# A change to a kernel

A Trainium2 kernel in Tile. Each change is traced through the code before it is run; then its result is given, and at the end why.

## The inputs

From the reference program:

~~~python
D_MODEL = 1024
BATCH = 1
SEQ = 1024
DEPTH = 1
DEC_BATCH = 8
DEC_SEQ = 1
PAST_LEN = 1024
PAGE_SIZE = 128
HEAD_DIM = 64
N_HEADS_A = D_MODEL // 128
N_KV_A = N_HEADS_A // 4
GROUP_A = N_HEADS_A // N_KV_A
CMP_BLK = 32
CMP_STRIDE = 16
SLC_BLK = 64
N_SEL = 16
WINDOW = 512
Q_BLOCK = 128
C_CONV = D_MODEL // 2
CONV_W = 31
N_MEM = 256
N_HEADS_M = 4
D_FF = ((8 * D_MODEL // 3 + 127) // 128) * 128
FFN_CONV_W = 3
ROPE_THETA = 500000.0
ROPE_DIM = HEAD_DIM // 4
EPS = 1e-6
BIG = 1e9
N_ROW_COMP = 4
Q_A_COLS = N_HEADS_A * HEAD_DIM
KV_A_COLS = 3 * 2 * N_KV_A * HEAD_DIM
GATE_A_COLS = 3 * N_HEADS_A
GLU_COLS = 2 * C_CONV
Q_M_COLS = N_HEADS_M * HEAD_DIM
MERGE_COLS = 3 * D_MODEL
IN_COLS = Q_A_COLS + KV_A_COLS + GATE_A_COLS + GLU_COLS + Q_M_COLS + MERGE_COLS
kernel_name = 'nsa_conformer_memory_hybrid_step'
~~~

The reference program's inputs, by name, type and shape:

~~~text
x_prompt: float32 [1, 1024, 1024]
x_sample: float32 [8, 1, 1024]
cache_nsa: float32 [1, 80, 128, 4, 2, 64]
cache_win: float32 [1, 8, 512, 2, 2, 64]
cache_conv: float32 [1, 8, 30, 512]
cache_ffn: float32 [1, 8, 2, 2816]
cache_mem: float32 [1, 8, 256, 2, 4, 64]
page_table: int32 [8, 8]
mem_prompt: float32 [1, 256, 1024]
norm_attn: float32 [1, 1024]
w_in: float32 [1, 1024, 5656]
q_norm: float32 [1, 64]
k_norm: float32 [1, 3, 64]
cmp_pe: float32 [1, 2, 32, 64]
w_cmp: float32 [1, 2, 32, 64, 64]
w_o_nsa: float32 [1, 512, 1024]
conv_w: float32 [1, 31, 512]
conv_b: float32 [1, 512]
conv_ln_g: float32 [1, 512]
conv_ln_b: float32 [1, 512]
w_o_conv: float32 [1, 512, 1024]
norm_mem: float32 [1, 1024]
w_mem_kv: float32 [1, 1024, 512]
mq_norm: float32 [1, 64]
mk_norm: float32 [1, 64]
w_o_mem: float32 [1, 256, 1024]
w_out: float32 [1, 1024, 1024]
norm_ffn: float32 [1, 1024]
w_ffn_up: float32 [1, 1024, 5632]
ffn_conv_w: float32 [1, 3, 2816]
ffn_conv_b: float32 [1, 2816]
w_ffn_down: float32 [1, 2816, 1024]
~~~

## The kernel

This version passes the check below. Parts that the changes do not touch are left out, as marked.

~~~python
import math
from contextlib import ExitStack
import concourse.bass as bass
import concourse.tile as tile
from concourse import mybir
F = mybir.dt.float32
R = mybir.dt.float32r
I32 = mybir.dt.int32
AF = mybir.ActivationFunctionType
OP = mybir.AluOpType
AX = mybir.AxisListType
PSUM = bass.MemoryType.PSUM
DRAM = bass.MemoryType.DRAM
T = 1032
TS = 1024
NB = 8
TW = 344
TH = 516
# ... lines 19 to 25 left out
for _n, _w in (("na", 8), ("nf", 8), ("nm", 8), ("qg", 1), ("kc", 1), ("ks", 1), ("kw", 1), ("mq", 1), ("mk", 1),
               ("cb", 4), ("lg", 4), ("lb", 4), ("fb", 22), ("cw", 4 * 31), ("fw", 22 * 3), ("pm", 1), ("vd", 1), ("hm", 1), ("hs", 1)):
    VEC[_n] = _off
# ... lines 29 to 34 left out
    pass
class Plan:
    LAT = {("PE", "ACT"): 200, ("PE", "DVE"): 290, ("ACT", "DVE"): 150, ("ACT", "PE"): 280, ("DVE", "PE"): 260,
           ("DVE", "ACT"): 180, ("POOL", "PE"): 240, ("ACT", "ACT"): 150, ("DVE", "DVE"): 125, ("POOL", "POOL"): 100,
# ... lines 39 to 45 stand in the diff
    def box(self, x):
        t, ap, off = x.tensor, x.ap, x.offset
        if bass.MemoryType.DRAM in str(x.space):
            return t.name, (0, 1, off, off + 1 + sum((n - 1) * abs(s) for s, n in ap)), None
        if t.name not in self.at:
            return t.name, (0, 128, 0, 512), None
        s0 = ap[0][0]
        start, end = self.at[t.name]
        p, f = off // s0, start + off % s0
        return "sbuf", (p, p + ap[0][1], f, f + 1 + sum((n - 1) * abs(s) for s, n in ap[1:])), (start, end, t.name)
    def touch(self, o, name, box, tile, write):
        t = tile if tile else (box[2], box[3], name)
        for part in range(t[0] // 512, (t[1] - 1) // 512 + 1):
            l = self.acc.setdefault((name, part), [])
            for b, q, w, u in l:
                if (write or w) and q is not o:
# ... lines 62 to 65 left out
                    if hit:
                        o.deps[q] = o.deps.get(q, False) or (w and not write)
# ... lines 68 to 71 left out
            l.append((box, o, write, t))
    def record(self, eng, method, f, a, k):
        o = Op()
        o.eng, o.fn, o.n, o.opt = eng, (lambda: f(*a, **k)), self.count, self.opt
        o.prio = self.count if self.prio is None else self.prio
        self.count += 1
        o.deps = {}
        outs = [a[0] if a else k["out"]]
        if "accum_out" in k:
            outs.append(k["accum_out"])
        if method == "tensor_tensor_reduce":
            outs.append(a[7])
        ins = [x for x in list(a[1:7]) + [v for n, v in k.items() if n not in ("out", "accum_out")] if self.is_ap(x)]
        if "in_offset" in k:
            ins.append(k["in_offset"].ap)
        for x in ins:
            self.touch(o, *self.box(x), False)
        for x in outs:
            self.touch(o, *self.box(x), True)
        if eng == "PE":
            self.touch(o, "group " + a[0].tensor.name, (0, 1, 0, 1), None, k.get("start", True))
# ... lines 93 to 102 stand in the diff
    @staticmethod
    def cost(eng, method, a, k, outs, ins):
        def size(x):
            return math.prod(x.shape[1:])
        n = max([size(x) for x in outs + ins if Plan.is_ap(x) and bass.MemoryType.DRAM not in str(x.space)] or [0])
        psum = any(bass.MemoryType.PSUM in str(x.space) for x in ins)
# ... lines 109 to 115 stand in the diff
            return max(107.0, c), min(0.0, c - 107.0)
        if eng == "ACT":
            return 0.8333 * n + (50.0 if psum else 92.0) + 95.0 * aps + (93.0 if "accum_out" in k else 0.0), 0
        if eng == "POOL":
# ... lines 120 to 172 stand in the diff
    def __getattr__(self, method):
        f = getattr(self._e, method)
        if not self._p.on:
            return f
        return lambda *a, **k: self._p.record(self._n, method, f, a, k)
class Arena:
    def __init__(self, nc, words, table):
        self.nc, self.table, self.live, self.count, self.at, self.twin = nc, table, {}, 0, {}, {}
        self.base = -(-nc.sbuf_base // 32) * 32
        nc.alloc_sbuf_tensor("slab", [128, words], F)
    def tensor(self, name, shape, dtype, word):
        self.count += 1
        x = self.nc.alloc_sbuf_tensor_at(f"{name}_{self.count}", list(shape), dtype, offset=self.base + 4 * word).ap()
        self.at[x.tensor.name] = (word, word + math.prod(shape[1:]))
        return x
    def plain(self, x):
        if x.tensor.name not in self.twin:
            self.twin[x.tensor.name] = self.tensor("plain", x.shape, F, self.at[x.tensor.name][0])
        return self.twin[x.tensor.name]
class Scope:
    def __init__(self, arena, name):
        self.arena, self.name, self.tiles, self.turn = arena, name, {}, {}
        self.at, self.end = arena.table[name]
        self.start = self.at
        for n, x in arena.live.items():
            assert self.end <= x.start or x.end <= self.start, (name, n)
        arena.live[name] = self
    def tile(self, shape, dtype, name, bufs=1):
        l = self.tiles.setdefault(name, [])
        i = self.turn.get(name, -1) + 1
        self.turn[name] = i
        if i < bufs:
            n = math.prod(shape[1:])
            s = self.at
            self.at += -(-n // 8) * 8
            assert self.at <= self.end, (self.name, self.at - self.start)
            x = self.arena.tensor(name, shape, dtype, s)
            l.append(x)
        return l[i % min(bufs, len(l))]
    def close(self):
        del self.arena.live[self.name]
class Banks:
# ... lines 215 to 217 left out
    def use(self, **names):
        self.names = {k: [self.all[i] for i in v] for k, v in names.items()}
    def __call__(self, name):
        i = self.turn.get(name, -1) + 1
# ... lines 222 to 233 left out
E0, LL = ('a', 'vp'), 'pp'
# ... lines 235 to 244 left out
WORDS = 53200
# ... lines 246 to 248 left out
LAY = {"cp": (0, 1496), "rp": (1496, 6616), "rw": (6616, 8152), "fs": (6616, 8152), "xb": (28792, 37048), "xt": (8152, 24664),
       "x4": (24664, 28792), "wp": (24664, 28792), "x2": (37048, 45304), "us": (45304, 47904), "wx": (47904, 52512),
       "v1": (52512, 53200), "fa": (37048, 42216), "g0a": (8152, 16408), "g0b": (28792, 37048), "g1a": (16408, 28792),
       "g1b": (50464, 52528), "ga": (43240, 45304), "acc": (37048, 43240), "acc0": (45824, 47904), "ra": (45304, 45824),
       "rb": (52528, 53200), "hpool": (8152, 25784), "yp": (8152, 24664),
       **{n: (25784 + a, 25784 + a + b) for n, (a, b) in _REL.items()}}
B4 = {'S': (4, 5, 6), 'PT': (2, 3, 1), 'PV': (7,), 'pj': (0,)}
# ... lines 256 to 262 stand in the diff
    dp = top.enter_context(tc.tile_pool(name="dp", bufs=1, space=DRAM))
    plan = Plan()
    arena = Arena(nc, WORDS, LAY)
    plan.at = arena.at
    bank = Banks(top.enter_context(tc.tile_pool(name="psum", bufs=1, space=PSUM)))
    bank.use(pj=(0, 1), tr=(2, 3), S=(4, 5), nn=(6,), sm=(7,))
    cp, rp, rw = [Scope(arena, n) for n in ("cp", "rp", "rw")]
    act, vec, pool, pe, sp = [Engine(plan, n, e) for n, e in (("ACT", nc.scalar), ("DVE", nc.vector), ("POOL", nc.gpsimd),
# ... lines 271 to 273 left out
    plan.on = True
    def table(name):
        plan.table("ACT", lambda: tc.keep_in_program_order(nc.scalar.preload_act_table_set(name)))
    def hi(e, out, in_, scale=None):
        if e == "a":
            act.activation(out, in_, AF.Copy, scale=1.0 if scale is None else scale)
        elif e == "p":
            pool.tensor_scalar(out, in_, 1.0 if scale is None else scale, 0.0, op0=OP.mult, op1=OP.add)
        elif scale is None:
            vec.tensor_copy(out, in_)
        else:
# ... lines 285 to 290 stand in the diff
    ident = cp.tile([128, 128], F, name="ident")
    vt = cp.tile([128, NVEC], F, name="vt")
    ones_f = cp.tile([128, 128], F, name="ones_f")
    bd_f = cp.tile([128, 128], F, name="bd_f")
# ... lines 295 to 302 left out
    def V(n, i=0):
        return vt[:, VEC[n] + i:VEC[n] + i + 1]
    specs = []
    def add_chunk(ap, n):
        ids = []
        for k0 in range(0, n, 4):
            m = min(4, n - k0)
            ids.append((len(specs), k0, m))
            specs.append((ap[:, k0:k0 + m], m))
        return ids
    LEAD = 3
    ws = {"dma": 0, "split": 0, "engines": E0, "lead": LEAD}
    wt_tiles, w_tiles = {}, {}
    def w_dma(i):
        ap, n = specs[i]
        t = rw.tile([128, 4, 128], F, name="wt", bufs=3)
        keep = plan.prio
        if plan.opt:
            plan.prio = ws.get("prio", 5e5)
        sp.dma_start(t[:, :n], ap)
        plan.prio = keep
        wt_tiles[i] = t
    def w_split(i):
        keep = plan.prio
        if plan.opt:
            plan.prio = ws.get("prio", 5e5)
# ... lines 329 to 336 left out
        plan.prio = keep
    def w_get(i):
# ... lines 339 to 344 left out
        while ws["dma"] < min(ws["split"] + 3, len(specs)):
            w_dma(ws["dma"])
            ws["dma"] += 1
        assert ws["split"] - i <= 5
        return w_tiles[i]
    def mm3(ps, wh, wl, xh, xl, start, stop, **k):
        pe.matmul(ps, wh, xh, start=start, stop=False, **k)
        pe.matmul(ps, wh, xl, start=False, stop=False, **k)
        pe.matmul(ps, wl, xh, start=False, stop=stop, **k)
    def unit(ids, ps, X, ks):
        c, nth = 0.0, 0
        for (i, k0, n) in ids:
# ... lines 357 to 360 left out
            for k in mine:
                xh, xl = X(k)
                mm3(ps, wh[:, k - k0], wl[:, k - k0], xh, xl, k == ks[0], k == ks[-1])
                c += 3 * (ps.shape[-1] / 2.4 + 3)
# ... lines 365 to 370 left out
    def rstd(ss, c, y0, ty, n):
        p = ss.shape[0]
        act.activation(y0, ss, AF.Ln, scale=c, bias=EPS)
        act.activation(y0, y0, AF.Exp, scale=-0.5)
        vec.scalar_tensor_tensor(ty, ss, EPS / c, y0, OP.add, OP.mult)
        vec.scalar_tensor_tensor(ty, ty, -0.5 * c, y0, OP.mult, OP.mult)
        vec.scalar_tensor_tensor(ty, ty, 1.5, y0, OP.add, OP.mult)
    hpool, ap_, xp_ = Scope(arena, "hpool"), Scope(arena, "ap"), Scope(arena, "x0")
    H = [(hpool.tile([128, 8, TW], R, name=f"hh{t}"), hpool.tile([128, 8, TW], R, name=f"hl{t}")) for t in range(3)]
    smp = hpool.tile([128, 10, NB], F, name="smp")
    qD = dp.tile([4, 128, T], F, name="qD")
# ... lines 382 to 393 stand in the diff
    order = ["a0", "a1", "mem0", "mem1", "mem2", "mem3", "a2", "b0", "b1", "b2", "a3", "b3", "qm0", "qm1", "q0", "q1", "q2", "q3", "kv2", "kv4", "kv0", "kv1", "kv3", "kv5"] + ["gm%d" % m for m in range(24)]
    def src(n):
        s = n.rstrip("0123456789")
        m = int(n[len(s):])
# ... lines 398 to 410 left out
    def load_n(t):
        x = xp_.tile([128, 3, 1024], F, name="xn", bufs=2)
        for i, (o, n) in enumerate(tiles[:3 if t < 3 else 2]):
# ... lines 414 to 423 left out
    def head_norm1(z, n, dim=128):
# ... lines 425 to 428 left out
        hi("p", sh[:dim, :n], sq[:dim, :n])
        lo("p", sl[:dim, :n], sq[:dim, :n], sh[:dim, :n])
        return sh, sl
    def head_norm2(z, n, shl, gain, out, dim=128):
# ... lines 433 to 436 left out
        ty = ap_.tile([128, TW], F, name="ty", bufs=2)
# ... lines 438 to 464 left out
    omT = bp.tile([128, 2, T], F, name="omT")
# ... lines 466 to 488 left out
    G = gp.tile([128, 4, 30 + T], F, name="G")
    CV = [gp.tile([128, T], F, name="CV")] + [G[:, c, 30:30 + T] for c in range(3)]
# ... lines 491 to 494 left out
    def conv(c):
        plan.opt, plan.prio = True, 8e5 + c
        acc = CV[c][:, 0:TS]
# ... lines 498 to 506 left out
        plan.opt, plan.prio = False, None
# ... lines 508 to 582 left out
    def flush():
        while later:
            later.pop(0)()
    def project(names, touter=False):
        seq = [(n, t) for t in range(3) for n in names] if touter else [(n, t) for n in names for t in range(3)]
# ... lines 588 to 618 left out
        ps = bank("pj")
# ... lines 620 to 634 left out
    def mem_attention():
# ... lines 636 to 658 left out
        def scores(h, ip):
            S = bank("S")
# ... lines 661 to 693 left out
        seq = [(h, ip) for h in range(4) for ip in range(4)]
        scores(*seq[0])
        yield 450.0
        for n, (h, ip) in enumerate(seq):
# ... lines 698 to 701 left out
            if n + 1 < len(seq):
                scores(*seq[n + 1])
                yield 450.0
            yield from values(h, ip)
    def conv_norm():
        sp.dma_start(d.o_convs, cst)
        for t in range(3):
            ss = bank("nn")
            for c in range(4):
                z = CV[c][:, tok(t)]
                sh = ap_.tile([128, TW], R, name="sqh", bufs=3)
                sl = ap_.tile([128, TW], R, name="sql", bufs=3)
                hi("a", sh, z)
                lo(LL[c % 2], sl, z, sh)
                pe.matmul(ss[:, :TW], ones, sh, start=(c == 0), stop=False)
                pe.matmul(ss[:, :TW], ones, sl, start=False, stop=(c == 3))
            for c in range(4):
                z = CV[c][:, tok(t)]
                vec.scalar_tensor_tensor(z, ss[:, :TW], -1.0 / 512, z, OP.mult, OP.add)
            ss = bank("nn")
            for c in range(4):
                sh, sl = head_norm1(CV[c][:, tok(t)], TW)
# ... lines 724 to 726 left out
            ty = ap_.tile([128, TW], F, name="ty", bufs=2)
            rstd(ss[:, :TW], 1.0 / 512, y0, ty, TW)
            for c in range(4):
                z = CV[c][:, tok(t)]
# ... lines 731 to 737 stand in the diff
        ap_.close()
    sc = {}
    KCF = VCF = None
    kcb = cp.tile([64, 4], F, name="kcb")
    idx = hpool.tile([128, NB], I32, name="idx")
    def page_index():
        p1 = bp.tile([128, NB], I32, name="pt1")
        sp.dma_start(p1, d.pt)
        vec.tensor_scalar(idx, p1, 16.0, V("pm"), op0=OP.mult, op1=OP.add)
    def gather(out, src_, b):
        pool.indirect_dma_start(out=out.rearrange("p r c -> p (r c)"), out_offset=None, in_=src_, in_offset=bass.IndirectOffsetOnAxis(ap=idx[:, b:b + 1], axis=0))
    def compress():
        kp = Scope(arena, "kc")
        wch, wcl, rtp = [], [], []
        for c in range(2):
# ... lines 753 to 756 left out
            hi("p", h, w)
            lo("p", l, w, h)
            wch.append(h)
            wcl.append(l)
            rf = kp.tile([128, TS], F, name="rf", bufs=1)
            sp.dma_start(rf, kvD[4 + c, :, 0:TS])
            rtp.append((kp.tile([128, 8, 256], R, name=f"rth{c}"), kp.tile([128, 8, 256], R, name=f"rtl{c}")))
            for par in range(2):
                for g in range(2):
                    i_ = rf[g * 64:(g + 1) * 64].rearrange("p (n l r) -> p n l r", l=8, r=2)[:, :, :, par]
                    hh, ll = (rtp[c][x][par * 64:(par + 1) * 64, :, g * 64:(g + 1) * 64].rearrange("p l n -> p n l") for x in range(2))
                    hi("a", hh, i_)
                    z = kp.tile([128, 64, 8], F, name="rfz", bufs=1)
                    act.activation(z[par * 64:(par + 1) * 64], i_, AF.Copy)
                    lo("v", ll, z[par * 64:(par + 1) * 64], hh)
            pq = kp.tile([128, 8, 2], F, name="pq", bufs=2)
            sp.dma_start(pq, d.pe[c])
            hi("p", rtp[c][0][:, :, 128:130], pq)
            lo("p", rtp[c][1][:, :, 128:130], pq, rtp[c][0][:, :, 128:130])
        raw = {}
        def load(b):
            r = kp.tile([128, 8, 256], F, name="raw", bufs=2)
# ... lines 779 to 827 left out
    def decode_prep():
# ... lines 829 to 881 left out
        for i in range(4):
# ... lines 883 to 885 left out
            s1 = kp.tile([64, 288], R, name="ks1", bufs=2)
# ... lines 887 to 893 left out
            ty = kp.tile([64, 288], F, name="kty", bufs=2)
# ... lines 895 to 901 left out
        vec.tensor_tensor(KCF, KCF, sw, op=OP.add)
# ... lines 903 to 928 left out
        S = bank("S")
# ... lines 930 to 978 left out
    def decode():
# ... lines 980 to 987 left out
        raw = {}
# ... lines 989 to 1014 left out
        S = [bank("S"), bank("S"),
             bank("nn")]
        Sm = bank("sm")
        for b in range(NB):
            rs, rw, rm = raw.pop((0, b))
            for n, src_ in enumerate((rs[:, 0:4], rs[:, 4:8], rw, rm.rearrange("p c n -> p (c n)"))):
                kh = kp.tile([128, 512], R, name="kth", bufs=TB)
                kl = kp.tile([128, 512], R, name="ktl", bufs=TB)
                if n < 2:
# ... lines 1024 to 1026 left out
                    src_ = tr
# ... lines 1028 to 1062 left out
        P = kp.tile([128, 12, NB, 16], R, name="dP")
# ... lines 1064 to 1086 left out
        for b in range(NB):
            rs, rw, rm = raw.pop((1, b))
            vS = kp.tile([128, 12, 2, 128], R, name="vS", bufs=VB)
            vM = kp.tile([128, 2, 2, 256], R, name="vM", bufs=VB)
            for i_, o in ((rs, vS[:, 0:8]), (rw.rearrange("p (t c) -> p t c", c=128), vS[:, 8:12]), (rm, vM)):
                hi(VH, o[:, :, 0], i_)
                lo(VL, o[:, :, 1], i_, o[:, :, 0])
            load_next()
            pv = bank("S")
            for t in range(12):
                pe.matmul(pv[0:16, 0:256], P[:, t, b], vS[:, t].rearrange("p x e -> p (x e)"), start=(t == 0), stop=False)
# ... lines 1098 to 1105 left out
            act.activation(zs, pv[0:16, 0:256].rearrange("p (x e) -> p x e", x=2), AF.Copy)
            act.activation(zm, pm[0:8].rearrange("p (x c e) -> p x c e", x=2, c=2), AF.Copy)
# ... lines 1108 to 1113 left out
        os_ = oS.rearrange("p b h -> p (b h)")
        vec.tensor_tensor(os_, os_, oB[:, 0:64], op=OP.add)
        i_ = oB[:, 64:128].rearrange("p (b c h) -> p b c h", c=2, h=4)
# ... lines 1117 to 1123 stand in the diff
        page_index()
        plan.opt, plan.prio = True, 9e5
        for b in range(NB):
            sp.dma_start(d.o_wins[b, 0:511], d.cw[b, 1:512])
        for m in range(GM1):
            gates(m)
        plan.opt, plan.prio = False, None
# ... lines 1131 to 1134 left out
        kcp = sc["kcp"] = Scope(arena, "kcp")
# ... lines 1136 to 1140 left out
    ws["engines"] = ("a", "v")
# ... lines 1142 to 1145 left out
    bp.close()
    oD = dp.tile([4, 128, T], F, name="oD")
    q4 = Scope(arena, "q4")
# ... lines 1149 to 1156 left out
    bank.use(**B4)
# ... lines 1158 to 1200 left out
    def unit4(g, i, hp, br):
# ... lines 1202 to 1205 left out
        P = q4.tile([128, 2, 1024 if br == "s" else 704], F, name="P" + br, bufs=2)
        st = q4.tile([128, 24], F, name="st", bufs=6)
        h = 4 * g + 2 * hp
        late = plan.prio
        plan.prio = late - AH
        for hh in range(2):
            q = qs[:, hh, i * 128:(i + 1) * 128]
            pieces = [(0, n)] if n <= 512 else [(0, n - 512), (n - 512, 512)]
            for x, (c, m) in enumerate(pieces):
                S = bank("S")
# ... lines 1216 to 1226 left out
        if br == "w":
            S = bank("S")
# ... lines 1229 to 1236 left out
        ns = 2 if br == "s" else 4
# ... lines 1238 to 1247 left out
        plan.prio = late
# ... lines 1249 to 1254 left out
        for x, grp in enumerate(groups):
# ... lines 1256 to 1274 left out
            for y, kt in enumerate(grp):
                v = VCP[:, g] if kt == "c" else VN[g, bi][:, k0 // 128 + kt]
                first = br == "w" and x == 0 and y == 0
# ... lines 1278 to 1289 left out
    plan.opt, plan.prio = True, 9e5
    ws["engines"] = W4
    ws["prio"] = FP
    for m in range(GM1, 24):
        gates(m)
    plan.opt, plan.prio = False, None
# ... lines 1296 to 1299 left out
    for c in range(4):
# ... lines 1301 to 1303 left out
        sp.dma_start(oD[c, :, TS:T], oz[:, c])
# ... lines 1305 to 1308 left out
    p0 = plan.count + 1000.0
    for n, (g, i, hp, br) in enumerate(keys4):
        if (i, br) == (ORD[3], "w"):
            plan.prio = p0 + n + BP
            if hp == 0:
                build_q(g, 1)
            elif g == 0:
                build_q(1, 0)
        if (g, i, hp, br) == (1, ORD[0], 0, "w"):
            plan.prio = p0 + n - 6.0
            build_k(1, 1)
            build_k(1, 0)
        plan.prio = p0 + n
        unit4(g, i, hp, br)
    plan.prio = None
    q4.close()
    e1, ep = Scope(arena, "e1"), Scope(arena, "ep")
    table("sigmoid_and_others")
# ... lines 1327 to 1334 stand in the diff
            for t in range(3):
                sg = ep.tile([128, TW], F, name="sg5", bufs=2)
                act.activation(sg, f[:, tok(t)], AF.Sigmoid)
                vec.tensor_tensor(f[:, tok(t)], f[:, tok(t)], sg, op=OP.mult)
        hi("a", X[0], f)
        lo("v", X[1], f, X[0])
    ep.close()
    ws["engines"] = ("p", "v")
    ws.pop("prio")
    hpool.close()
    bank.use(pj=(0, 1, 2, 3, 4, 5), ss=(6, 7))
    yp, gp5 = Scope(arena, "yp"), Scope(arena, "gp5")
# ... lines 1347 to 1349 left out
    branches = ((1, oC, 0, range(0, 4)), (2, oM, 4, range(4, 6)), (0, oN, 6, range(6, 10)))
# ... lines 1351 to 1357 left out
    for n, (m, (br, X, k0, ks)) in enumerate(seq5):
        if n + 1 < len(seq5):
            gate_load(seq5[n + 1][0], seq5[n + 1][1][0])
        g = gq.pop((m, br))
        act.activation(g, g, AF.Sigmoid)
        for t in range(3):
            ps = pj()
            drain(unit(wo_ids[m], ps[:, :TW], lambda k: (X[0][:, k - k0, tok(t)], X[1][:, k - k0, tok(t)]), ks))
# ... lines 1366 to 1369 left out
            else:
# ... lines 1371 to 1374 left out
                if br == 0:
                    hi("a", Y[0][:, m, tok(t)], yf)
                    lo("v", Y[1][:, m, tok(t)], yf, Y[0][:, m, tok(t)])
    gp5.close()
    e1.close()
    xs, wp, xb, us, wx, v1 = [Scope(arena, n) for n in ("x2", "wp", "xb", "us", "wx", "v1")]
    X2 = [xs.tile([128, 8, TH], F, name=f"x2{h}") for h in range(2)]
    for h in range(2):
        for q in range(2):
            sp.dma_start(X2[h][:, 4 * q:4 * q + 4], d.xT[h, :, 4 * q:4 * q + 4])
    table("natural_log_exp_and_others")
# ... lines 1386 to 1403 stand in the diff
        del defer[:]
        for f in old:
            f()
    norm0 = []
    for h in range(2):
        ss = [bank("ss") for x in range(2)]
        for m in range(8):
            for x in range(2):
                ps = pj()
                cols = slice(h * TH + x * TP_, h * TH + (x + 1) * TP_)
                drain(unit(wout_ids[h][m], ps[:, :TP_], lambda k: (Y[0][:, k, cols], Y[1][:, k, cols]), range(8)))
                run_defer()
                z = X2[h][:, m, pieces[x]]
                vec.tensor_tensor(z, z, ps[:, :TP_], op=OP.add)
                sq = wp.tile([128, TP_], F, name="sq_", bufs=3)
                sh = wp.tile([128, TP_], R, name="sqh_", bufs=3)
                sl = wp.tile([128, TP_], R, name="sql_", bufs=3)
                act.activation(sq, z, AF.Square)
                hi("p", sh, sq)
                lo("v", sl, sq, sh)
                def sums(m=m, ss=ss[x], sh=sh, sl=sl):
# ... lines 1425 to 1431 stand in the diff
        if h == 0:
# ... lines 1433 to 1458 stand in the diff
        if u[0] == "d":
            c0, nc_ = dgroups[u[1]]
            t = rawt[n % 2][:, :nc_ * 256].rearrange("p (c m) -> p c m", m=256)
            sp.dma_start(t, d.wdn[u[2]][:, c0:c0 + nc_])
# ... lines 1463 to 1466 left out
        for i in range(2):
            t = rawt[(2 * n + i) % 4].rearrange("p (c m) -> p c m", m=128)
            sp.dma_start(t, d.wup[(22 if u[0] == "v" else 0) + 2 * u[1] + i])
# ... lines 1470 to 1489 stand in the diff
            add(r[0, 1], r[0, 1], r[0, 0], OP.subtract)
        src_ = {"1": r[0, 0], "2": r[0, 1], "6": r[0, 0], "5": s1, "3": r[0, 1], "7": r[1, 0], "4": r[1, 1]}[p]
        if units[n][0] == "d":
            i = wst["slot"]
            wst["slot"] += 1
            i, q = i // 2, i % 2 * 2
        else:
            i, q = wst["slot"] // 2, 0
            wst["slot"] += 2
# ... lines 1499 to 1506 stand in the diff
        while wst["prep"] < min(j + lead + 1, len(seq)):
            w_prep(wst["prep"])
            wst["prep"] += 1
        wh, wl = w_tiles.pop(("s", j))
        k = wh.shape[1]
        if p == "1":
            bk[n] = {b: [bank(b) for _ in range(2)] for b in "ABC"}
        ps = bk[n][{"1": "A", "6": "A", "7": "A", "4": "A", "5": "B", "3": "B", "2": "C"}[p]]
# ... lines 1515 to 1521 left out
    bank.use(A=(0, 1, 2, 3), B=(4, 5), C=(6, 7))
    fs = Scope(arena, "fs")
    FS = fs.tile([128, 22, NB, 3], F, name="FS")
# ... lines 1525 to 1531 stand in the diff
        a = fa.tile([128, T], F, name="ua", bufs=4)
        w = [V("fw", c * 3 + k) for k in range(3)]
        vec.tensor_scalar(a[:, 0:TS], u[:, 2:2 + TS], w[2], V("fb", c), op0=OP.mult, op1=OP.add)
        vec.scalar_tensor_tensor(a[:, 0:TS], u[:, 1:1 + TS], w[1], a[:, 0:TS], OP.mult, OP.add)
        vec.scalar_tensor_tensor(a[:, 0:TS], u[:, 0:TS], w[0], a[:, 0:TS], OP.mult, OP.add)
        vec.tensor_copy(FS[:, c, :, 2], u[:, 2 + TS:2 + T])
        vec.tensor_copy(UO[:, c], u[:, TS:TS + 2])
        s3 = fs.tile([128, NB, 3], F, name="s3", bufs=2)
        wv = vt[:, VEC["fw"] + c * 3:VEC["fw"] + c * 3 + 3]
        vec.tensor_tensor(s3, FS[:, c], wv[:, None, :].to_broadcast([128, NB, 3]), op=OP.mult)
        vec.tensor_reduce(a[:, TS:T], s3, AX.X, OP.add)
        vec.tensor_scalar(a[:, TS:T], a[:, TS:T], V("fb", c), None, op0=OP.add)
        act.activation(a, a, AF.Gelu_apprx_tanh)
        gA[c] = a
    def up_product(j):
        n, p = seq[j]
        kind, pr = units[n]
        for x, ps in product(j, XB, UPL):
            def out(i, h):
# ... lines 1551 to 1618 stand in the diff
        s_.close()
    wx.close()
    S_ = {n: Scope(arena, n) for n in ("g0a", "g0b", "g1a", "g1b", "fs", "acc", "acc0", "ra", "rb")}
    rB = S_["g0b"].tile([128, 2, T], F, name="rB")
    tmp = S_["fs"].tile([128, 2, TH], F, name="tmp")
# ... lines 1624 to 1632 stand in the diff
        z = {(i, h): (rA, rB)[i][:, :k, h * TH:(h + 1) * TH] for i in range(2) for h in range(2)}
# ... lines 1634 to 1658 stand in the diff
    for g in range(len(dgroups)):
        if g + 1 < len(dgroups):
            g_load(g + 1, 0)
            g_load(g + 1, 1)
        for p in range(4):
            if p == 1 and g + 1 < len(dgroups):
                g_prep(g + 1)
            for _ in range(7):
                P = seq[j][1]
# ... lines 1668 to 1676 stand in the diff
                j += 1
            if g == RG:
                for m in range(2 * p, 2 * p + 2):
# ... lines 1680 to 1687 stand in the diff
                        y = slice(h * TH, (h + 1) * TH)
# ... lines 1689 to 1695 stand in the diff
    "o_mem": (4, 128, 256),
}
def _constants():
# ... lines 1699 to 1702 left out
    def rope(pos):
        ang = pos.astype(f)[None, :] * inv[:, None]
        C = np.ones((64, len(pos)), f)
        S = np.zeros((64, len(pos)), f)
# ... lines 1707 to 1710 left out
    C, S = rope(np.concatenate([np.arange(1024), np.full(8, 1024)]))
    c["ropeC"], c["ropeS"] = np.concatenate([C, C]), np.concatenate([S, S])
    end = np.arange(64) * 16 + 31
    C, S = rope(end)
# ... lines 1715 to 1722 left out
    c["mc"] = np.where((end[None, None, :] <= q) & (np.arange(64) < 63)[None, None, :], f(0), big)
# ... lines 1724 to 1818 left out
    for n, shape in _OUTS.items():
        setattr(d, n, nc.dram_tensor(n, shape, F, kind="ExternalOutput").ap())
# ... lines 1821 to 1829 left out
~~~

## The check

Each version is built for the chip and then run in the instruction-level simulator with its race detector on. The run must end, and the outputs must be finite and agree with the reference within bounds. A version can fail by a data race, a semaphore race, a deadlock, NaN or inf, wrong values, a read of memory that it has not written, or a refusal by the build. The simulator fills memory that was never written with NaN and refuses most reads of bytes that still belong to an earlier tile. Tile gives a tile its slot at its first write; tiles of one tag take their slots in the order in which the code first writes them, while other ready work may be reordered; a deadlock over slots is found when the kernel is built.

## Change 1, to the kernel above

~~~diff
--- before.py
+++ after.py
@@ -39,7 +39,7 @@
            ("PE", "PE"): 0}
     def __init__(self):
         self.on, self.opt, self.prio, self.count = False, False, None, 0
-        self.acc, self.new, self.wait, self.free, self.floor, self.done = {}, [], {}, {}, 0.0, []
+        self.acc, self.new, self.wait, self.free, self.done = {}, [], {}, {}, []
     @staticmethod
     def is_ap(x):
         return hasattr(x, "tensor") and hasattr(x, "ap")
@@ -93,10 +93,17 @@
         if method == "activation" and a[2] not in (AF.Copy, AF.Square):
             self.touch(o, "table", (0, 1, 0, 1), None, False)
         o.ns, o.lat = self.cost(eng, method, a, k, outs, ins)
+        o.alts = None
         self.new.append(o)
+        return o, outs, ins
+    def record_any(self, forms):
+        o, outs, ins = self.record(*forms[0])
+        o.alts = {}
+        for eng, method, f, a, k in forms:
+            o.alts[eng] = ((lambda f=f, a=a, k=k: f(*a, **k)),) + self.cost(eng, method, a, k, outs, ins)
     def table(self, eng, fn):
         o = Op()
-        o.eng, o.fn, o.n, o.opt, o.prio, o.deps, o.ns, o.lat = eng, fn, self.count, False, self.count, {}, 1300.0, 0
+        o.eng, o.fn, o.n, o.opt, o.prio, o.deps, o.ns, o.lat, o.alts = eng, fn, self.count, False, self.count, {}, 1300.0, 0, None
         self.count += 1
         self.touch(o, "table", (0, 1, 0, 1), None, True)
         self.new.append(o)
@@ -109,7 +116,7 @@
         aps = sum(1 for x in ins if size(x) == 1 and n > 1)
         if "dma" in method:
             x = outs[0]
-            return (1040.0, 3000) if eng == "POOL" else (60.0 + math.prod(x.shape) * 4 / 180.0, 2000)
+            return (1040.0, 3000) if eng == "POOL" else (max(500.0, math.prod(x.shape) / 89.0), 2000)
         if eng == "PE":
             c = size(outs[0]) * (2 if method == "transpose" else 1 if a[1].dtype == R else 4)
             c = c / 2.4 + 3.0
@@ -120,53 +127,58 @@
             return (2.1 * n + 150.0 if method == "tensor_tensor" else 0.8333 * n + 161.0 + 83.0 * aps), 0
         two = method in ("tensor_copy", "tensor_scalar", "memset") and not psum
         return (0.52 if two else 1.0417) * n + 69.0 + 61.0 * aps, 0
-    def flush(self, rest=False):
-        done, users, left = self.wait, {}, 0
-        cand = {}
+    def flush(self):
+        users, heaps, n = {}, {}, 0
         for o in self.new:
-            o.left, o.ready = 0, 0.0 if o.opt else self.floor
-            for q, raw in o.deps.items():
-                if q.__dict__.get("end") is None:
-                    users.setdefault(q, []).append((o, raw))
-                    q.__dict__.setdefault("users", []).append((o, raw))
-                    o.left += 1
-                else:
-                    o.ready = max(o.ready, self.after(q, o, raw))
+            o.left = len(o.deps)
+            for q in o.deps:
+                users.setdefault(q, []).append(o)
             if not o.left:
-                self.wait.setdefault(o.eng, []).append(o)
-        self.pending = getattr(self, "pending", 0) + sum(1 for o in self.new if not o.opt)
-        self.rest = getattr(self, "rest", 0) + sum(1 for o in self.new if o.opt)
-        self.new = []
-        while self.pending or (rest and self.rest):
+                self.enter(o)
+        n = len(self.new)
+        while n:
             best = None
             for e, l in self.wait.items():
+                f = self.free.get(e, 0.0)
+                l = [o for o in l if o.alts is None or self.first(e, o)]
                 if not l:
                     continue
-                f = self.free.get(e, 0.0)
-                t = max(f, min(o.ready for o in l))
-                o = min((o for o in l if o.ready <= t + SLK[e]), key=lambda o: (o.prio, o.n))
-                t = max(f, o.ready)
+                t = max(f, min(o.ready[e] for o in l))
+                o = min((o for o in l if o.ready[e] <= t + SLK[e]), key=lambda o: (o.prio, o.n))
+                t = max(f, o.ready[e])
                 if best is None or t < best[0]:
-                    best = (t, o)
-            t, o = best
-            self.wait[o.eng].remove(o)
+                    best = (t, o, e)
+            t, o, e = best
+            for x in (o.alts or (e,)):
+                self.wait[x].remove(o)
+            if o.alts:
+                o.eng, (o.fn, o.ns, o.lat) = e, o.alts[e]
             self.done.append(o)
-            o.end = self.free[o.eng] = t + o.ns
+            o.end = self.free[e] = t + o.ns
             o.fn()
-            if o.opt:
-                self.rest -= 1
-            else:
-                self.pending -= 1
-                self.floor = max(self.floor, o.end + 300.0)
-            for u, raw in o.__dict__.pop("users", ()):
-                u.ready = max(u.ready, self.after(o, u, raw))
+            n -= 1
+            for u in users.pop(o, ()):
                 u.left -= 1
                 if not u.left:
-                    self.wait.setdefault(u.eng, []).append(u)
-    def after(self, q, o, raw):
-        if q.eng == o.eng and not raw:
+                    self.enter(u)
+    def enter(self, o):
+        o.ready = {e: max([self.after(q, e, raw) for q, raw in o.deps.items()] or [0.0]) for e in (o.alts or (o.eng,))}
+        for e in o.ready:
+            self.wait.setdefault(e, []).append(o)
+    def first(self, e, o):
+        end = max(self.free.get(e, 0.0), o.ready[e]) + o.alts[e][1]
+        for x in o.alts:
+            if x != e:
+                t = max(self.free.get(x, 0.0), o.ready[x])
+                t += sum(q.alts[x][1] if q.alts else q.ns for q in self.wait[x]
+                         if q is not o and (q.prio, q.n) < (o.prio, o.n) and q.ready[x] <= t)
+                if t + o.alts[x][1] < end:
+                    return False
+        return True
+    def after(self, q, e, raw):
+        if q.eng == e and not raw:
             return q.end
-        return q.end + q.lat + self.LAT.get((q.eng, o.eng), 200)
+        return q.end + q.lat + self.LAT.get((q.eng, e), 200)
 class Engine:
     def __init__(self, plan, name, eng):
         self._p, self._n, self._e = plan, name, eng
@@ -256,7 +268,7 @@
 FP, GSB, OTB, CVP = 0.0, 3, 4, 8e5
 AH, BP = 2.5, 4.0
 SLK = {'PE': 30.0, 'ACT': 60.0, 'DVE': 60.0, 'POOL': 60.0, 'SP': 60.0}
-NH, NL, NA, UH, UL, US, VM7, GH, GL, GS, UPL, DNL, RG = "a", "vp", "v", "a", "vvp", "vp", "ppp", "a", "vp", "v", 3, 7, 2
+HE, LE, UPL, DNL, RG = "ap", "vp", 3, 8, 2
 ORD = (7, 6, 5, 4, 3, 2, 1, 0)
 RB, RW, TB, VB, KH = 3, 3, 2, 2, 'p'
 def _body(tc, nc, d, top):
@@ -285,6 +297,20 @@
             vec.tensor_scalar(out, in_, scale, None, op0=OP.mult)
     def lo(e, out, in_, h):
         (vec if e == "v" else pool).tensor_tensor(out, in_, h.bitcast(F), op=OP.subtract)
+    def either(*forms):
+        plan.record_any([(e._n, m, getattr(e._e, m), a, k) for e, m, a, k in forms])
+    def hi_(out, in_, engines="ap"):
+        f = {"a": (act, "activation", (out, in_, AF.Copy), dict(scale=1.0)),
+             "p": (pool, "tensor_scalar", (out, in_, 1.0, 0.0), dict(op0=OP.mult, op1=OP.add)),
+             "v": (vec, "tensor_copy", (out, in_), {})}
+        either(*[f[e] for e in engines])
+    def two_(out, x, y, op, engines="vp"):
+        either(*[({"v": vec, "p": pool}[e], "tensor_tensor", (out, x, y), dict(op=op)) for e in engines])
+    def lo_(out, in_, h, engines="vp"):
+        two_(out, in_, h.bitcast(F), OP.subtract, engines)
+    def split_(h, l, x):
+        hi_(h, x, HE)
+        lo_(l, x, h, LE)
     def halves2(z, x, f):
         act.activation(z, f, AF.Copy, scale=V("hs"))
         vec.scalar_tensor_tensor(x, f, V("hm"), z.bitcast(F), OP.mult, OP.add)
@@ -382,12 +408,12 @@
     kvD = dp.tile([6, 128, T], F, name="kvD")
     qmD = dp.tile([2, 128, T], F, name="qmD")
     kmD = dp.tile([2, 128, 256], F, name="kmD")
-    cnD = dp.tile([128, 4, T], F, name="cnD")
-    omD = dp.tile([128, 2, T], F, name="omD")
+    cnD = dp.tile([4, 128, T], F, name="cnD")
+    omD = dp.tile([2, 128, T], F, name="omD")
     gaD = dp.tile([24, T], F, name="gaD")
     gmD = dp.tile([24, 128, T], F, name="gmD")
-    xD = dp.tile([128, 8, T], F, name="xD")
-    gD = dp.tile([128, 22, T], F, name="gD")
+    xD = dp.tile([2, 8, 128, TH], F, name="xD")
+    gD = dp.tile([22, 128, T], F, name="gD")
     chunks = {}
     for m in range(4):
         chunks["a%d" % m] = None
@@ -731,7 +757,7 @@
                 vec.scalar_tensor_tensor(z, z, V("lg", c), ty, OP.mult, OP.mult)
                 vec.tensor_scalar(z, z, V("lb", c), None, op0=OP.add)
         for c in range(4):
-            sp.dma_start(cnD[:, c], CV[c])
+            sp.dma_start(cnD[c], CV[c])
         mp.close()
         vm.close()
         gp.close()
@@ -1117,7 +1143,7 @@
         for c in range(2):
             for par in range(2):
                 vec.tensor_copy(omT[par * 64:(par + 1) * 64, c, TS:T], i_[par * 64:(par + 1) * 64, :, c, 2 * c + par])
-        sp.dma_start(omD, omT)
+        sp.dma_start(omD.rearrange("c p t -> p c t"), omT)
         kp.close()
         sc["dq"].close()
     def side():
@@ -1327,8 +1353,8 @@
     oC = [e1.tile([128, 4, T], R, name=f"oC{x}") for x in range(2)]
     oM = [e1.tile([128, 2, T], R, name=f"oM{x}") for x in range(2)]
     oN = [e1.tile([128, 4, T], R, name=f"oN{x}") for x in range(2)]
-    for x, (X, src_) in enumerate([((oC[0][:, c], oC[1][:, c]), cnD[:, c]) for c in range(4)] +
-                                   [((oM[0][:, c], oM[1][:, c]), omD[:, c]) for c in range(2)] + [((oN[0][:, c], oN[1][:, c]), oD[c]) for c in range(4)]):
+    for x, (X, src_) in enumerate([((oC[0][:, c], oC[1][:, c]), cnD[c]) for c in range(4)] +
+                                   [((oM[0][:, c], oM[1][:, c]), omD[c]) for c in range(2)] + [((oN[0][:, c], oN[1][:, c]), oD[c]) for c in range(4)]):
         f = ep.tile([128, T], F, name="ld5", bufs=3)
         sp.dma_start(f, src_)
         if x < 4:
@@ -1386,18 +1412,17 @@
     pieces = [slice(x * TP_, (x + 1) * TP_) for x in range(2)]
     XB = {n: [xb.tile([128, 4, TH], R, name=f"B{n}{x}") for x in "hl"] for n in "12"}
     defer = []
-    def split(X, z, n, k):
-        hi(NH[k % len(NH)], X[0][n], z)
-        lo(NL[k % len(NL)], X[1][n], z, X[0][n])
+    def split(X, z, n):
+        split_(X[0][n], X[1][n], z)
     def ffn_rstd(ss):
         y0 = wp.tile([128, TH], F, name="y0_")
         ty = wp.tile([128, TH], F, name="ty_")
         for x in range(2):
             rstd(ss[x][:, :TP_], 1.0 / 1024, y0[:, pieces[x]], ty[:, pieces[x]], TP_)
         return ty
-    def ffn_z(h, k, ty, e="v"):
+    def ffn_z(h, k, ty):
         z = X2[h][:, k]
-        (vec if e == "v" else pool).scalar_tensor_tensor(z, z, V("nf", k), ty, OP.mult, OP.mult)
+        vec.scalar_tensor_tensor(z, z, V("nf", k), ty, OP.mult, OP.mult)
         return z
     def run_defer():
         old = list(defer)
@@ -1425,7 +1450,11 @@
                     pe.matmul(ss[:, :TP_], ones, sh, start=(m == 0), stop=False)
                     pe.matmul(ss[:, :TP_], ones, sl, start=False, stop=(m == 7))
                 defer.append(sums)
-            sp.dma_start(xD[:, m, h * TH:(h + 1) * TH], X2[h][:, m])
+            sp.dma_start(xD[h, m], X2[h][:, m])
+            if h:
+                act.activation(X2[1][:, m], X2[1][:, m], AF.Copy, scale=V("nf", m))
+                if m > 3:
+                    two_(X2[1][:, m - 4], X2[1][:, m], X2[1][:, m - 4], OP.subtract)
             if norm0:
                 norm0.pop(0)()
         run_defer()
@@ -1433,26 +1462,26 @@
             ty0 = ffn_rstd(ss)
             for k in range(8):
                 def one(k=k):
-                    split(XB["12"[k // 4]], ffn_z(0, k, ty0), (slice(None), k % 4), k)
+                    split(XB["12"[k // 4]], ffn_z(0, k, ty0), (slice(None), k % 4))
                 norm0.append(one)
     yp.close()
     rw.close()
     xt = Scope(arena, "xt")
-    for n in "6537":
+    for n in "6753":
         XB[n] = [xt.tile([128, 4, TH], R, name=f"B{n}{x}") for x in "hl"]
-    t2_ = us.tile([128, TH], F, name="t2")
+    t2_ = arena.tensor("t2", [128, 4, TH], F, arena.at[XB["3"][1].tensor.name][0])
     uS = [us.tile([128, 2 + T], F, name=f"uS{i}") for i in range(2)]
     ty1 = ffn_rstd(ss)
-    wst = {"raw": 0, "prep": 0, "slot": 0, "n": 0}
+    wst = {"raw": 0, "prep": 0, "slot": 0}
     raws, slot = {}, {}
-    s1t = wx.tile([128, 512], F, name="s1")
+    s1t = [wx.tile([128, 512], F, name="s1"), us.tile([128, 512], F, name="s1")]
     rawt = [wx.tile([128, 1024], F, name=f"raw{i}") for i in range(4)]
     NU = 22
     units = [("u", p) if v == 0 else ("v", p) for p in range(11) for v in range(2)]
     dgroups = [(0, 4), (4, 4), (8, 4), (12, 4), (16, 4), (20, 2)]
     units += [("d", j, p) for j in range(len(dgroups)) for p in range(4)]
-    PR = "1265374"
-    seq = [(0, "1"), (0, "2"), (1, "1"), (1, "2")] + [(0, p) for p in PR[2:]] + [(1, p) for p in PR[2:]]
+    PR = "1267453"
+    seq = [(n, p) for n in range(2) for p in "12"] + [(0, "6"), (1, "6")] + [(n, p) for n in range(2) for p in PR[3:]]
     seq += [(n, p) for n in range(2, len(units)) for p in PR]
     def raw_load(n):
         u = units[n]
@@ -1470,20 +1499,19 @@
             for j in range(2):
                 raws[n][i, j] = t[:, 4 * j:4 * j + 4]
     def add(out, x, y, op):
-        e = US[wst["n"] % len(US)]
-        wst["n"] += 1
-        (vec if e == "v" else pool).tensor_tensor(out, x, y, op=op)
+        two_(out, x, y, op)
     def w_prep(j):
         n, p = seq[j]
         if n not in raws:
             raw_load(n)
         r = raws[n]
         k = r[0, 0].shape[1]
-        s1 = s1t[:, :k * 128].rearrange("p (c m) -> p c m", m=128)
+        s1 = (s1t[n % 2] if n < NU else s1t[0][:, n % 2 * 256:])[:, :k * 128].rearrange("p (c m) -> p c m", m=128)
         if p == "6":
             add(s1, r[1, 0], r[1, 1], OP.add)
             add(r[1, 0], r[0, 0], r[1, 0], OP.subtract)
             add(r[0, 0], s1, r[0, 0], OP.subtract)
+        elif p == "7":
             if n + 1 < len(units) and n + 1 not in raws:
                 raw_load(n + 1)
         elif p == "3":
@@ -1499,8 +1527,7 @@
         if i not in slot:
             slot[i] = [rp.tile([128, 4, 128], R, name=nm, bufs=5) for nm in ("wh", "wl")]
         h, l = [x[:, q:q + k] for x in slot[i]]
-        hi(UH[j % len(UH)], h, src_)
-        lo(UL[j % len(UL)], l, src_, h)
+        split_(h, l, src_)
         w_tiles["s", j] = (h, l)
     def product(j, B, lead):
         n, p = seq[j]
@@ -1525,7 +1552,7 @@
     UO = fs.tile([128, 22, 2], F, name="UO")
     sp.dma_start(FS, d.cffn)
     v11 = v1.tile([128, TH], F, name="v11")
-    vS = {(0, 0): v11}
+    vS = {(0, 0): v11, (0, 1): fs.tile([128, TH], F, name="v12")}
     gA = {}
     def take_u(c, i):
         u = uS[i]
@@ -1551,68 +1578,73 @@
                 if kind == "u":
                     return uS[i][:, 2 + h * TH + x * TP_:2 + h * TH + (x + 1) * TP_]
                 return vS[i, h][:, pieces[x]]
-            if p in "165":
-                act.activation(out(*{"1": (0, 0), "6": (0, 1), "5": (1, 1)}[p]), ps, AF.Copy)
-            elif p in "237":
-                o = out(*{"2": (0, 0), "3": (0, 1), "7": (1, 1)}[p])
+            if p in "167":
+                act.activation(out(*{"1": (0, 0), "6": (0, 1), "7": (1, 1)}[p]), ps, AF.Copy)
+            elif p in "235":
+                o = out(*{"2": (0, 0), "3": (0, 1), "5": (1, 1)}[p])
                 vec.tensor_tensor(o, o, ps, op=OP.add)
             elif kind == "u":
                 act.activation(out(1, 0), ps, AF.Copy)
             else:
                 a = gA[2 * pr + 1][:, pieces[x]]
                 vec.tensor_tensor(a, a, ps, op=OP.mult)
-        if kind == "u" and p in "34":
-            take_u(2 * pr + (p == "4"), int(p == "4"))
+        if kind == "u" and p in "35":
+            take_u(2 * pr + (p == "5"), int(p == "5"))
         if kind == "v":
-            for q, i, h in (("3", 0, 0), ("3", 0, 1), ("7", 1, 1)):
+            for q, i, h in (("3", 0, 0), ("3", 0, 1), ("5", 1, 1)):
                 if p == q:
                     a = gA[2 * pr + i][:, h * TH:(h + 1) * TH]
-                    (vec if VM7[i + h] == "v" else pool).tensor_tensor(a, a, vS[i, h], op=OP.mult)
-            if p in "34":
-                c = 2 * pr + (p == "4")
-                sp.dma_start(gD[:, c], gA[c])
+                    two_(a, a, vS[i, h], OP.mult)
+            if p in "35":
+                c = 2 * pr + (p == "5")
+                sp.dma_start(gD[c], gA[c])
     for i in range(2):
         vec.memset(uS[i][:, 0:2], 0.0)
-    def norm1():
-        A_ = (slice(None),)
+    Z0, Z1 = X2
+    A_ = (slice(None),)
+    def sub(o, x, y):
+        two_(o, x, y, OP.subtract)
+    def norm1(p):
         for k in range(4):
-            z, zz = ffn_z(1, k, ty1), ffn_z(1, k + 4, ty1)
-            nadd(X2[0][:, k], z, X2[0][:, k], k)
-            nadd(t2_, zz, X2[0][:, k], k + 1)
-            split(XB["6"], t2_, A_ + (k,), k)
-            nadd(X2[0][:, k + 4], X2[0][:, k + 4], t2_, k)
-        wp.close()
-        x4 = Scope(arena, "x4")
-        XB["4"] = [x4.tile([128, 4, TH], R, name=f"B4{x}") for x in "hl"]
-        for k in range(4):
-            split(XB["5"], X2[0][:, k], A_ + (k,), k)
-        for k in range(4):
-            split(XB["3"], X2[1][:, k + 4], A_ + (k,), k)
-        for k in range(4):
-            nadd(X2[1][:, k], X2[1][:, k + 4], X2[1][:, k], k)
-            split(XB["7"], X2[1][:, k], A_ + (k,), k)
-        for k in range(4):
-            split(XB["4"], X2[0][:, k + 4], A_ + (k,), k)
-        xs.close()
-        return x4
-    def nadd(o, x, y, k):
-        (vec if NA[k % len(NA)] == "v" else pool).tensor_tensor(o, x, y, op=OP.subtract)
-    x4 = norm1()
+            t2, a, b = t2_[:, k], Z1[:, k], Z1[:, k + 4]
+            if p == 0:
+                two_(a, a, ty1, OP.mult)
+                two_(t2, a, Z0[:, k], OP.add)
+                split(XB["6"], t2, A_ + (k,))
+            elif p == 1:
+                split(XB["7"], a, A_ + (k,))
+            elif p == 2:
+                sub(Z0[:, k + 4], Z0[:, k + 4], t2)
+                split(XB["4"], Z0[:, k + 4], A_ + (k,))
+            elif p == 3:
+                two_(b, b, ty1, OP.mult)
+                sub(Z0[:, k], b, t2)
+                split(XB["5"], Z0[:, k], A_ + (k,))
+            else:
+                split(XB["3"], b, A_ + (k,))
+    norm1(0)
+    wp.close()
+    x4 = Scope(arena, "x4")
+    XB["4"] = [x4.tile([128, 4, TH], R, name=f"B4{x}") for x in "hl"]
+    late = {(1, "1"): 1, (0, "6"): 2, (1, "6"): 3, (0, "7"): 4}
     table("gelu_apprx_tanh_and_others")
-    fa = Scope(arena, "fa")
-    vS[0, 1] = fa.tile([128, TH], F, name="v12")
-    vS[1, 1] = fa.tile([128, TH], F, name="v22")
-    ga = Scope(arena, "ga")
-    rA = ga.tile([128, 2, T], F, name="rA")
     def g_load(g, part):
         c0, n = dgroups[g]
         k = n // 2
-        sp.dma_start((rB if part else rA)[:, :k], gD[:, c0 + part * k:c0 + (part + 1) * k])
+        sp.dma_start((rB if part else rA)[:, :k], gD[c0 + part * k:c0 + (part + 1) * k].rearrange("c p t -> p c t"))
     nup = 7 * NU
     for j in range(nup):
         if j == nup - 14:
+            ga = Scope(arena, "ga")
+            rA = ga.tile([128, 2, T], F, name="rA")
             g_load(0, 0)
         up_product(j)
+        if seq[j] in late:
+            norm1(late[seq[j]])
+        if seq[j] == (0, "7"):
+            xs.close()
+            fa = Scope(arena, "fa")
+            vS[1, 1] = fa.tile([128, TH], F, name="v22")
     sp.dma_start(d.o_ffnp, UO)
     sp.dma_start(d.o_ffns, FS)
     for s_ in (xb, xt, x4, us, v1, fa, fs):
@@ -1624,9 +1656,9 @@
     acc = [S_["acc0"].tile([128, T], F, name=f"acc{m}") for m in range(2)] + [S_["acc"].tile([128, T], F, name=f"acc{m}") for m in range(2, 8)]
     xr = [S_[n].tile([128, TH], F, name="xr") for n in ("ra", "rb")]
     GB = [{}, {}]
-    for p, sc_ in zip("1256374", ("g0b", "g0b", "g0b", "g0a", "g0a", "g0a", "g0a")):
+    for p, sc_ in zip("1267453", ("g0b", "g0b", "g0b", "g0a", "g0a", "g0a", "g0a")):
         GB[0][p] = [S_[sc_].tile([128, 2, TH], R, name=f"G{p}{x}") for x in "hl"]
-    for p, sc_ in zip("1265374", ("g1a",) * 6 + ("g1b",)):
+    for p, sc_ in zip("1267453", ("g1a",) * 6 + ("g1b",)):
         GB[1][p] = [S_[sc_].tile([128, 2, TH], R, name=f"G{p}{x}") for x in "hl"]
     def g_prep(g):
         k = dgroups[g][1] // 2
@@ -1634,25 +1666,20 @@
         n_ = (slice(None), slice(0, k))
         t_ = tmp[:, :k]
         X = GB[g % 2]
-        c = [0]
         def sp_(p, f):
-            c[0] += 1
-            hi(GH[c[0] % len(GH)], X[p][0][n_], f)
-            lo(GL[c[0] % len(GL)], X[p][1][n_], f, X[p][0][n_])
-        def ad_(o, x, y):
-            c[0] += 1
-            (vec if GS[c[0] % len(GS)] == "v" else pool).tensor_tensor(o, x, y, op=OP.subtract)
+            split_(X[p][0][n_], X[p][1][n_], f)
+        ad_ = two_
         sp_("1", z[0, 0])
         sp_("2", z[1, 0])
-        ad_(z[0, 0], z[0, 1], z[0, 0])
-        ad_(t_, z[1, 1], z[0, 0])
+        ad_(z[0, 1], z[1, 1], z[0, 1], OP.subtract)
+        ad_(t_, z[0, 1], z[0, 0], OP.add)
         sp_("6", t_)
-        ad_(z[1, 0], z[1, 0], t_)
+        sp_("7", z[0, 1])
+        ad_(z[1, 0], z[1, 0], t_, OP.subtract)
+        sp_("4", z[1, 0])
+        ad_(z[0, 0], z[1, 1], t_, OP.subtract)
         sp_("5", z[0, 0])
         sp_("3", z[1, 1])
-        ad_(z[0, 1], z[1, 1], z[0, 1])
-        sp_("7", z[0, 1])
-        sp_("4", z[1, 0])
     g_load(0, 1)
     g_prep(0)
     j = nup
@@ -1668,9 +1695,9 @@
                 for x, ps in product(j, {q: [v[:, :dgroups[g][1] // 2] for v in w] for q, w in GB[g % 2].items()}, DNL):
                     def o(i, h):
                         return acc[2 * p + i][:, h * TH + x * TP_:h * TH + (x + 1) * TP_]
-                    t_ = {"1": ((0, 0),), "2": ((0, 0),), "6": ((0, 1),), "5": ((1, 1),), "3": ((0, 1),), "7": ((1, 1),), "4": ((1, 0),)}[P]
+                    t_ = {"1": ((0, 0),), "2": ((0, 0),), "6": ((0, 1),), "7": ((1, 1),), "4": ((1, 0),), "5": ((1, 1),), "3": ((0, 1),)}[P]
                     for i, h in t_:
-                        if g == 0 and P in "1654":
+                        if g == 0 and P in "1674":
                             act.activation(o(i, h), ps, AF.Copy)
                         else:
                             vec.tensor_tensor(o(i, h), o(i, h), ps, op=OP.add)
@@ -1680,8 +1707,8 @@
                     for h in range(2):
                         y = slice(h * TH, (h + 1) * TH)
                         x_ = xr[h]
-                        sp.dma_start(x_, xD[:, m, y])
-                        pool.tensor_tensor(acc[m][:, y], acc[m][:, y], x_, op=OP.add)
+                        sp.dma_start(x_, xD[h, m])
+                        two_(acc[m][:, y], acc[m][:, y], x_, OP.add)
             if g == len(dgroups) - 1:
                 for m in range(2 * p, 2 * p + 2):
                     for h in range(2):
@@ -1689,7 +1716,7 @@
                         sp.dma_start(d.o_y[:, m, y], acc[m][:, y])
     plan.on = False
     with tc.manual_schedule(engines=MANUAL):
-        plan.flush(True)
+        plan.flush()
 _OUTS = {
     "o_y": (128, 8, T), "o_rows": (4, 128, T), "o_win": (2, 128, T), "o_wins": (8, 512, 256),
     "o_convp": (128, 4, 30), "o_convs": (128, 4, 8, 31), "o_ffnp": (128, 22, 2), "o_ffns": (128, 22, 8, 3),
~~~

### Trace

1. Hunks in diff order, without judgement.
- Plan: `floor`, `pending` and `rest` go. `alts`, `record_any`, `enter` and `first` come, so an op can be placed on one of several engines. The DMA cost changes.
- Constants: `HE, LE, UPL, DNL, RG`, with DNL going from 7 to 8. New helpers are `either`, `hi_`, `two_`, `lo_`, `split_`.
- DRAM tiles cnD, omD, xD and gD get block-first shapes, and their DMAs are re-indexed.
- The projection loop of the second half scales X2[1] by `nf` and subtracts blocks early.
- `t2_` moves from `us` to the words of XB["3"][1]; `s1t` becomes two tiles.
- PR and seq become order 1,2,6,7,4,5,3. vS[0,1] moves to fs.
- `norm1` is cut into five phases, called through `late`; `wp.close()` and x4 come after phase 0.
- `g_prep`, GB order, output evacuation and the tail follow the new order.

2. Scheduler. Does replaying the queue lose an edge? `o.left = len(o.deps)`, and each finished op decrements its users; an op enters its lists only at zero. An op with alternatives sits in each engine's list, and `for x in (o.alts or (e,)): self.wait[x].remove(o)` clears them all. `first` could reject an op on every engine only if each estimate beat the other strictly; the rival's start adds queued work, so two engines can each name the other. If e rejects for x, then x's own end plus extra queue is below e's end, so x's own end is below too, and e's estimate with its queue is not below x's. At least one engine keeps it. No stall appears.

3. Operands of the alternatives. `two_`, `hi_` and `lo_` are called on X2, t2_, XB, raw, gA, acc and xr, among others, all SBUF. PSUM evacuations stay on `act.activation(... ps ...)` and `vec.tensor_tensor(... ps ...)`. The Trainium skill's PSUM page bars GpSimd from PSUM, and no new Pool form has such an operand. Legal.

4. DRAM shapes. xD is [2,8,128,TH], written `xD[h, m]` and read `xD[h, m]` into a [128,TH] tile. gD[c] is written as [128,T] and read as a slice rearranged "c p t -> p c t" into rA[:, :k]. omD and cnD match likewise.

5. Space. fs holds 1536 words: FS 528, UO 48, s3 two of 24, v12 520, sum 1144. us holds 2600: uS 2 x 1040 plus s1 512, sum 2592. wx holds 4608: 512 + 4096, exactly full. xt holds 16512 = 8 x 2064. x4 holds 4128 = 2 x 2064. All fit.

6. Algebra of the right operand. With B11 = Z0[0:4], B21 = Z0[4:8], B12 = Z1[0:4], B22 = Z1[4:8], the old T1 = B12-B11, T2 = B22-T1, T3 = B22-B12, and product 4 took B21-T2. New: a = (B22-B12)*ty1 = T3, t2 = T3+B11 = T2, Z0[k+4]-t2 is the fourth operand, b-t2 = B22-T2 = T1. The same holds in `g_prep`. The in-loop scaling of X2[1] follows the square and the xD store, so those read the unscaled value in program order.

7. Evacuation. Bank A collects 1, 6, 7, 4, and B collects 5, 3. A copy after 7 gives P1+P6+P7 in (1,1); 4 is copied to (1,0) for a `u` unit, and for a `v` unit multiplied into gA; 5 adds to (1,1); 3 adds P5+P3 to (0,1). Half i=1 is complete after 5, and i=0 after 3, which is where `take_u` and the products stand. The start flags of the accumulation are in left-out lines.

8. Weight prep. For "6", s1, r10 and r00 are set; "7" reads r10, "5" s1, "3" r01-r00, "4" r11. The next raw load comes at "7". For n=1 it loads unit 2 into raw0 and raw1, after (0,"3") was prepared, since the seq puts all of unit 0 before (1,"7"). For DNL 8, preparation reaches j+8, so nine half slots are live of the ten in five buffers. Fine.

9. First trips of the up loop: (0,1), (0,2), (1,1), (1,2), (0,6), (1,6), (0,7), (0,4), (0,5), (0,3). XB6 is written in phase 0; XB7 after (1,1), before (0,7); XB4 after (0,6), before (0,4); XB5 after (1,6); XB3 after (0,7). Each is written before its reader. t2_ shares words with XB3 low, written only in phase 4, after phase 3's last read of t2. fa opens after xs closes, before (0,"5") uses it.

10. Who still needs wp after its close? ty1 is `wp.tile([128, TH], F, name="ty_")`. Phase 0 reads it in `two_(a, a, ty1, OP.mult)`. Then come `wp.close()` and `x4 = Scope(arena, "x4")`. But phase 3 has `two_(b, b, ty1, OP.mult)`, a later read of ty1.

11. Addresses. LAY gives wp and x4 both (24664, 28792). XB["4"] high takes 24664..26728 and low 26728..28792, the whole range. From the printed tiles, sq_, sqh_ and sql_ take 9 x 264 = 2376, y0_ 520, then ty_ at offset 2896, words 27560..28076. In XB4 low this is words 832..1348 of the tile, blocks k=1 and k=2. Wherever ty_ lies in wp, XB4 covers it.

12. Order of the two. `late` runs phase 2 after (0,"6") and phase 3 after (1,"6"). Phase 2 executes `split(XB["4"], Z0[:, k + 4], ...)` for k=0..3, so lo writes blocks 1 and 2 over ty1. Phase 3 then multiplies Z1[:, 4..7] by those words. Does something renew ty1 or normalise b earlier? The loop scales b by `nf` only; phase 0 multiplies only a. Nothing does. Does the plan reorder? `touch` works on slab words, so the phase 3 read gets an edge from the XB4 writes: the order is enforced, the wrong way round for the value.

13. What the value is. The overwritten words are the low residuals of the split, finite and far smaller than a reciprocal root mean square. So B22 in the second token half is nearly zero, XB5 and XB3 are wrong for all k, and products 5 and 3 carry that into u, v and o_y. No NaN source shows: the words were written. The scope check only compares live scopes, and wp was closed, so the build does not object. No unordered pair arises, as the reads and writes overlap by address and are ordered.

14. Weighing. The one fault is certain on every schedule: ty1 is overwritten by XB4 before its last use. A refusal over a stale tile is the lesser possibility, since the slab tensors are placed by hand at fixed addresses, and the same reuse is how the arena works throughout. The forecast is a run that ends with finite outputs, o_y and the FFN states of the second token half off by far more than the bounds.

Verdict before the run: it gives wrong values (chance of passing: 4 in 100).

### Result

The version read memory that it had not written, or went out of bounds.

~~~text
RuntimeError: Attempt to read data for sbuf tensor ty__267_345 (id: 273) accessed memory that's potentially conflicting with
  - B4l_290_368 (line 197, 
~~~

## Trying a fix

Steps 10 to 12 found it: the refused read of `ty__267_345` (id 273) is phase 3's use of `ty1`; `B4l_290_368` (line 197, message cut there) is `XB["4"]` low. Both `ty1` multiplications must precede that tile; phase 0 already holds one, so the second moves there.

~~~diff
--- before.py
+++ after.py
@@ -1612,4 +1612,5 @@
                 two_(t2, a, Z0[:, k], OP.add)
                 split(XB["6"], t2, A_ + (k,))
+                two_(b, b, ty1, OP.mult)
             elif p == 1:
                 split(XB["7"], a, A_ + (k,))
@@ -1618,5 +1619,4 @@
                 split(XB["4"], Z0[:, k + 4], A_ + (k,))
             elif p == 3:
-                two_(b, b, ty1, OP.mult)
                 sub(Z0[:, k], b, t2)
                 split(XB["5"], Z0[:, k], A_ + (k,))
~~~

All reads of `ty1` now precede the first write of `XB["4"]`, and the address edges keep that order. Phases 1 and 2 do not read `b`, so phases 3 and 4 see the same normalised block, multiplied once. No tile or word is added. The remaining risk is a second fault hidden behind the early stop, in the reordered products, the accumulation flags in left-out lines or the down projection; the recounted algebra and spaces make that less likely than a pass. Chance of passing: 87 in 100.

The patched version passed the check.

The run confirms the cure: with `two_(b, b, ty1, OP.mult)` in phase 0, the last read of `ty1` comes before `wp.close()`, and the check passes (not run on a chip). It gives up only the late place of that multiplication, which no longer stands after product (1,"6"); the five phases stay. The printed code has no other read of `ty1` after `wp.close()`. The change's other hunks passed together; none was tested alone.

## Why change 1 failed

The deciding rule is the simulator's check on whose bytes a read takes. The stated check gives it as refusing bytes that still belong to an earlier tile; the run shows it refusing also a read through the older tile of bytes that a newer one has taken.

Before the change, `norm1` ran `ffn_z(1, k, ty1), ffn_z(1, k + 4, ty1)` for all four `k` ahead of `wp.close()`, so `ty1` had no reader left when `x4` was opened.

A chip would compute wrong values. By the code the addresses coincide and `touch` orders write before read (its overlap test stands in left-out lines), so `b` would be scaled by split residuals (not run).

The trace in hindsight. Steps 10 to 12 reached the real cause, and the address count of step 11 holds. Step 14 went wrong in choosing the outcome. It called "a refusal over a stale tile" the lesser possibility because the tensors are "placed by hand at fixed addresses, and the same reuse is how the arena works throughout". That was assumed, not tested: the stated check exempts no hand-placed tensor, and the run shows one refused.

The reuse that step 9 followed is also of another kind: `t2_` lies over `XB["3"][1]`, but its last read, `sub(Z0[:, k], b, t2)` in phase 3, precedes the phase 4 writes, so the old name is not read after the new one is written. `ty1` breaks that pattern.

Step 13 followed the value to the outputs, but the run stops at the read itself, before any output is compared. Its wrong values describe what a chip would compute (not run). Step 2 also says in passing that "two engines can each name the other", which is false: each rejection needs the rival's end plus its queued work to be below the own end, and both cannot hold at once. Its conclusion that no stall appears stands.

To carry over. When phases are spread past the close of a scope whose words another scope reuses, list the last read of each old tile against the first write of the new one on the same words. Most reads of those words through the old tile after that write are met by the simulator as a refused access before any output is compared.
